# A change to a kernel

A Trainium2 kernel in Tile. Each change is traced through the code before it is run; then its result is given, and at the end why.

## The inputs

From the reference program:

~~~python
D_MODEL = 1024
BATCH = 1
SEQ = 2048
DEPTH = 2
DEC_BATCH = 8
DEC_SEQ = 4
PAST_LEN = 2048
PAGE_SIZE = 128
D_MIX = D_MODEL
HEAD_DIM = 64
ATT_WIDTH = D_MIX // 2
ATT_HEADS = ATT_WIDTH // HEAD_DIM
ATT_KV_HEADS = ATT_HEADS // 4
GROUP = ATT_HEADS // ATT_KV_HEADS
KV_WIDTH = ATT_KV_HEADS * HEAD_DIM
WINDOW = 128
ROPE_DIM = HEAD_DIM // 4
ROPE_THETA = 500000.0
DN_DK = 128
DN_DV = 128
DN_WIDTH = D_MIX - ATT_WIDTH
DN_HEADS = DN_WIDTH // DN_DV
DN_CONV_CH = DN_HEADS * (2 * DN_DK + DN_DV)
CONV_W = 4
CHUNK = 64
N_IN = 2 * ATT_WIDTH + 2 * KV_WIDTH + DN_CONV_CH + DN_WIDTH + 2 * DN_HEADS
EPS = 1e-6
kernel_name = 'hybrid_swa_sink_gated_delta_step'
F32 = jnp.float32
_drawn_inputs = setup_inputs
def setup_inputs(seed: int = 0) -> dict:
    key = jax.random.key(seed)
    ks = jax.random.split(key, 20)
    wb = min(WINDOW, PAST_LEN)
    nrm = jax.random.normal
    x_prompt = nrm(ks[0], (BATCH, SEQ, D_MODEL), F32)
    x_sample = nrm(ks[1], (DEC_BATCH, DEC_SEQ, D_MODEL), F32)
    cache_win_k = nrm(ks[2], (DEPTH, DEC_BATCH, wb, ATT_KV_HEADS, HEAD_DIM), F32)
    cache_win_v = nrm(ks[3], (DEPTH, DEC_BATCH, wb, ATT_KV_HEADS, HEAD_DIM), F32)
    state_conv = nrm(ks[4], (DEPTH, DEC_BATCH, CONV_W - 1, DN_CONV_CH), F32)
    state_delta = 0.1 * nrm(ks[5], (DEPTH, DEC_BATCH, DN_HEADS, DN_DK, DN_DV), F32)
    norm_g = 1.0 + 0.02 * nrm(ks[6], (DEPTH, D_MODEL), F32)
    w_in = nrm(ks[7], (DEPTH, D_MODEL, N_IN), F32) * (D_MODEL ** -0.5)
    q_norm_g = 1.0 + 0.02 * nrm(ks[8], (DEPTH, HEAD_DIM), F32)
    k_norm_g = 1.0 + 0.02 * nrm(ks[9], (DEPTH, HEAD_DIM), F32)
    sinks = 0.5 * nrm(ks[10], (DEPTH, ATT_HEADS), F32)
    conv_w = nrm(ks[11], (DEPTH, CONV_W, DN_CONV_CH), F32) * (CONV_W ** -0.5)
    a_log = jnp.log(jax.random.uniform(ks[12], (DEPTH, DN_HEADS), F32, 1.0, 16.0))
    dt = jnp.exp(jax.random.uniform(ks[13], (DEPTH, DN_HEADS), F32, math.log(1e-3), math.log(1e-1)))
    dt_bias = dt + jnp.log(-jnp.expm1(-dt))
    dn_norm_g = 1.0 + 0.02 * nrm(ks[14], (DEPTH, DN_DV), F32)
    w_out = nrm(ks[15], (DEPTH, D_MIX, D_MODEL), F32) * (D_MIX ** -0.5)
    return {'x_prompt': x_prompt, 'x_sample': x_sample, 'cache_win_k': cache_win_k,
            'cache_win_v': cache_win_v, 'state_conv': state_conv, 'state_delta': state_delta,
            'norm_g': norm_g, 'w_in': w_in, 'q_norm_g': q_norm_g, 'k_norm_g': k_norm_g,
            'sinks': sinks, 'conv_w': conv_w, 'a_log': a_log, 'dt_bias': dt_bias,
            'dn_norm_g': dn_norm_g, 'w_out': w_out}
def setup_inputs(seed=0):
    import zlib
    import numpy as np
    out = dict(_drawn_inputs(seed))
    spreads = {}
    factors = {'q_norm_g': 32.147, 'sinks': 200.0, 'dn_norm_g': 5.034}
    for name, (base, spread) in spreads.items():
        noise = np.random.default_rng([zlib.crc32(name.encode()), seed]).standard_normal(out[name].shape)
        drawn = base * np.exp(spread * noise) if base else spread * noise
        out[name] = __import__('jax').numpy.asarray(drawn.astype(out[name].dtype))
    for name, factor in factors.items():
        out[name] = (out[name] * factor).astype(out[name].dtype)
    return out
~~~

## The kernel

This version passes the check below. Parts that the changes do not touch are left out, as marked.

~~~python
from contextlib import ExitStack, nullcontext
from types import SimpleNamespace
import numpy as np
import concourse.bass as bass
import concourse.tile as tile
from concourse import mybir
from concourse._compat import with_exitstack
F32 = mybir.dt.float32
F32R = mybir.dt.float32r
BF16 = mybir.dt.bfloat16
I32 = mybir.dt.int32
AF = mybir.ActivationFunctionType
ALU = mybir.AluOpType
AX = mybir.AxisListType
P = 128
D = 1024
SEQ = 2048
DEPTH = 2
NB_S = 8
LS = 4
TS = NB_S * LS
PAST = 2048
HD = 64
WIN = 128
DC = 1536
EPS = 1e-6
T = 512
NG = SEQ // T
NT = T // P
W0C = 264
NEG = -1.0e30
LOG1P_C = [1.0 / (2 * n + 1) for n in range(8)]
BLOCKS = [(True, 0), (True, 1), (False, 0), (True, 2), (True, 3), (True, 4), (True, 5), (False, 1), (True, 6), (True, 7)]
Z_KQV = (W0C, W0C + 1024, W0C + 1536)
Z_AQ, Z_DG, Z_AG = W0C + 512, W0C + 2048, W0C + 2560
C_ID, C_U, C_SU, C_SL = 0, 128, 256, 384
C_END = 512
W = dict(k1=4, pre0=13, pre1=19, q0=17, q1=31, inv0=20, inv1=41, invv=-3, att0=23, att1=46, qk0=36, qk1=38, sc0=44, sc1=52, sa0=-4, sa1=17, sp0=7, sp1=26, sh0=60, shd=8, shl=10, wla=4, wraw=3, xn0=2, xn1=8, sla=3, md0=53, md1=55, ma0=45)
R3 = 3 * TS
S_COS, S_SIN, S_U, S_B, S_TRI, S_STR, S_BM = 0, 16, 32, 128, 224, 256, 288
S_END = 296
def _constants():
    i = np.arange(P)
    c = np.zeros((P, C_END), np.float32)
    c[:, C_ID:C_ID + P] = np.eye(P, dtype=np.float32)
    c[:, C_U:C_U + P] = i[:, None] <= i[None, :]
    c[:, C_SU:C_SU + P] = i[None, :] > i[:, None]
    c[:, C_SL:C_SL + P] = i[None, :] < i[:, None]
    tri = np.where(i[:, None] <= i[None, :], 0.0, NEG)
    half = 8
    inv = np.power(np.float32(500000.0), -np.arange(half, dtype=np.float32) / np.float32(half)).astype(np.float32)
    def tables(pos):
        ang = pos.astype(np.float32)[:, None] * inv[None, :]
        co, si = np.cos(ang), np.sin(ang)
        return np.concatenate([co, co], 1), np.concatenate([-si, si], 1)
    rot = np.zeros((NG, P, 2, NT, 16), np.float32)
    for b in range(SEQ // P):
        co, si = tables(b * P + i)
        rot[b // NT, :, 0, b % NT], rot[b // NT, :, 1, b % NT] = co, si
    s = np.zeros((R3, S_END), np.float32)
    t = np.arange(TS)
    co, si = tables(PAST + t % LS)
    same = (t[:, None] // LS) == (t[None, :] // LS)
    for i in range(3):
        r = slice(i * TS, (i + 1) * TS)
        s[r, S_COS:S_COS + 16] = co
        s[r, S_SIN:S_SIN + 16] = si
        for j in range(3):
            s[r, S_U + j * TS:S_U + (j + 1) * TS] = same & (t[:, None] <= t[None, :])
            s[r, S_B + j * TS:S_B + (j + 1) * TS] = same
        s[r, S_TRI:S_TRI + TS] = np.where(same & (t[:, None] <= t[None, :]), 0.0, NEG)
        s[r, S_STR:S_STR + TS] = same & (t[:, None] < t[None, :])
        s[r, S_BM:S_BM + NB_S] = (t[:, None] // LS) == np.arange(NB_S)[None, :]
    row = np.arange(P)
    b4, l = row // 32, row % 4
    m = np.full((P, 2, 160), NEG, np.float32)
    for b2 in range(2):
        m[:, b2, :WIN] = np.where(np.arange(WIN)[None, :] > l[:, None], 0.0, NEG)
        ok = ((b2 * 4 + b4)[:, None] == (t // LS)[None, :]) & ((t % LS)[None, :] <= l[:, None])
        m[:, b2, WIN:] = np.where(ok, 0.0, NEG)
# ... lines 81 to 87 left out
def run(gen):
    while True:
        try:
            next(gen)
        except StopIteration as e:
            return e.value
class Tasks:
    def __init__(self):
        self.t = []
        self.at = 0
    def add(self, gen, n, s, e):
        self.t.append([gen, n, s, e, 0])
    def step(self):
        self.at += 1
        for x in self.t:
            gen, n, s, e, done = x
            if self.at > s:
                want = n if self.at >= e else n * (self.at - s) // (e - s)
                while x[4] < want:
                    next(gen, None)
# ... lines 108 to 113 left out
def hybrid_kernel(ctx, tc, a):
    nc = tc.nc
    V, A, G, PE = nc.vector, nc.scalar, nc.gpsimd, nc.tensor
    def pool(name, bufs=1, space=None):
        kw = {} if space is None else {"space": space}
        return ctx.enter_context(tc.tile_pool(name=name, bufs=bufs, **kw))
    cp = pool("cp")
# ... lines 121 to 131 left out
    def f4(shape, dt=F32, name="f4"):
        return f4p.tile(shape, dt, tag="f4", name=name, bufs=5)
    def f2(shape, dt=F32, name="f2"):
        return f2p.tile(shape, dt, tag="f2", name=name, bufs=9)
    def g8(shape, name):
        return gp.tile(shape, F32, tag="g8", name=name, bufs=3)
    def mmt(shape):
        return ps_mm.tile(shape, F32, tag="mm", name="mm")
    def xt_(shape):
        return ps_x.tile(shape, F32, tag="x", name="px")
    def smt(shape, nm, bufs=2):
        return sm.tile(shape, F32, tag=nm, name=nm, bufs=bufs)
    dma = nc.sync.dma_start
    cst = cp.tile([P, C_END], F32, name="cst")
# ... lines 146 to 148 left out
    ones = cp.tile([P, P], F32, name="ones")
    identb = cp.tile([P, P], BF16, name="identb")
    tsb = cp.tile([P, P + 16], BF16, name="tsb")
    trib, selb = tsb[:, 0:P], tsb[:, P:]
    cs_s = cp.tile([R3, S_END], F32, name="cs_s")
    junk = cp.tile([P, P], BF16, name="junk")
    negc = cp.tile([P, 1], F32, name="negc")
    def rsqrt(out, x):
        n, m = x.shape
        t = sm.tile([P, 16], F32, tag="rs_t", name="rs_t", bufs=2)[:n, :m]
        V.tensor_scalar(t.bitcast(I32), x.bitcast(I32), 1, None, op0=ALU.logical_shift_right)
        V.tensor_scalar(out.bitcast(I32), t.bitcast(I32), -1, 0x5F3759DF, op0=ALU.mult, op1=ALU.add)
        for _ in range(3):
            V.scalar_tensor_tensor(t, out, -0.5, x, op0=ALU.mult, op1=ALU.mult)
            V.tensor_mul(t, t, out)
            V.scalar_tensor_tensor(out, t, 1.5, out, op0=ALU.add, op1=ALU.mult)
    def silu2(out, z, n, m):
        th = f2([P, m], name="th")
        A.activation(th[:n], z, AF.Tanh, scale=0.5)
        V.scalar_tensor_tensor(out, th[:n], 1.0, z, op0=ALU.add, op1=ALU.mult)
    kT = gp.tile([P, 4, (NT + 1) * P], F32R, tag="kT", name="kT", bufs=1)
    y1 = dr.tile([NG, 8, P, T], F32, name="y1")
    ys1 = dr.tile([TS, D], F32, name="ys1")
    def pieces_of(l):
        for k in range(8):
            yield a["w0"][l, :, k:k + 1, :], False
        for feat, b in BLOCKS:
            if feat:
                for i in range(4):
                    yield a["wf"][l, b, :, 2 * i:2 * i + 2, :], False
            else:
                for k in range(8):
                    yield a["wt"][l, b, :, k:k + 1, :], False
# ... lines 182 to 184 left out
    def pieces():
        for l in range(DEPTH):
            stash = []
            for gi in range(NG):
                for n, (src, out) in enumerate(pieces_of(l)):
                    if gi == 0:
                        kk, m = src.shape[1:]
                        stash.append(dr.tile([P, 2, kk, m], F32, name=f"hl{l}_{n}"))
                    yield src, stash[n], gi == 0, gi == 0 or (gi == 2 and out)
    wsrc = pieces()
    wready = []
    def fetch(first=False):
        while len(wready) < W["wla"]:
# ... lines 198 to 201 left out
            with nullcontext() if first else tc.high_priority():
                raw = None
                if whole:
                    raw = wp.tile([P, kk, m], F32, tag="raw", name="raw", bufs=W["wraw"])
                    dma(raw, src)
                hl = wp.tile([P, 2, kk, m], F32R, tag="hl", name="hl", bufs=W["wla"] + 1)
                if split:
                    A.copy(hl[:, 0], raw)
                    G.tensor_sub(hl[:, 1], raw, hl[:, 0].bitcast(F32))
                else:
                    dma(hl.bitcast(F32), half)
            wready.append([hl[:, 0], hl[:, 1], raw, False, (half, hl.bitcast(F32)) if split else None])
    def getw():
        fetch()
        w = wready.pop(0)
        if w[4]:
            dma(*w[4])
        return w
    PASSES = ((0, 0), (0, 1), (1, 0))
    tk = Tasks()
    def layer(l):
        L = SimpleNamespace(l=l)
        def lt(shape, nm, src=None):
            t = lp.tile(shape, F32, tag=nm, name=nm, bufs=1)
            if src is not None:
                dma(t, src)
            return t
        L.x_in, L.xs_in = (a["x_prompt"], a["x_sample"]) if l == 0 else (y1, ys1)
        L.y_out, L.ys_out = (y1, ys1) if l == 0 else (a["y_prompt"], a["y_sample"])
        L.g8 = smt([P, 8], "g8")
        dma(L.g8, a["norm_g"][l])
# ... lines 233 to 246 left out
        V.tensor_scalar(L.dngh, dng, 0.5, None, op0=ALU.mult)
        L.halo = lt([P, 12, 3], "halo")
        V.memset(L.halo, 0.0)
        L.S = gp.tile([P, 4, P], F32, tag="S", name="S", bufs=2)
        V.memset(L.S, 0.0)
        L.vt = None
        L.zs = dr.tile([TS, 3336], F32, name=f"zs{l}")
        L.xxs = dr.tile([NB_S, 7, DC], F32, name=f"xxs{l}")
        dma(L.xxs[:, 0:3, :], a["state_conv"][l])
        yield
    def x_norm(L, gi, out, first=False):
        xs = []
        for i in range(4):
            x = f4([P, 2, T], name="x")
            dma(x, L.x_in[gi, 2 * i:2 * i + 2].rearrange("k p t -> p k t"))
            xs += [x[:, 0], x[:, 1]]
        yield
        for k in range(8):
            sq = f2([P, T], name="xsq")
            A.activation(sq, xs[k], AF.Square)
            if k == 0:
                acc = sq
            else:
                V.tensor_add(acc, acc, sq)
            if k % 2:
# ... lines 272 to 279 left out
        R = xt_([P, T])
        for tt in range(NT):
            PE.matmul(R[:, tt * P:(tt + 1) * P], rs[:, tt:tt + 1].to_broadcast([P, P]), ident, start=True, stop=True)
        if not first:
            pr, R = R, f2([P, T], name="R")
            A.copy(R, pr)
        out += [xs, R]
        yield
    def x_scale(L, kh, x, out):
        xT = tp_.tile([P, 2, 4, T], F32R, tag="T", name="xT", bufs=2)
        out.append(xT)
        xs, R = x
        for i in range(4):
            k = 4 * kh + i
            V.scalar_tensor_tensor(xs[k], xs[k], L.g8[:, k:k + 1], R, op0=ALU.mult, op1=ALU.mult)
            A.copy(xT[:, 0, i], xs[k])
            V.tensor_sub(xT[:, 1, i], xs[k], xT[:, 0, i].bitcast(F32))
            yield
    def sx_stage(L, out):
        xst = f4([TS, D], name="xst")
        dma(xst, L.xs_in)
        yield
        ss, rs = smt([TS, 1], "sxss"), smt([TS, 1], "sxrs")
        A.activation(f2([TS, D], BF16, name="xsq"), xst, AF.Square, accum_out=ss)
# ... lines 304 to 306 left out
        V.tensor_scalar(xst, xst, rs, None, op0=ALU.mult)
        yield
        sT = wk.tile([P, 8, TS], F32, tag="sT", name="sxT", bufs=1)
        pt = xt_([P, 8, TS])
        for k in range(8):
            PE.transpose(pt[:, k, :], xst[:, k * P:(k + 1) * P], ident[:TS, :TS])
        V.tensor_mul(sT, pt, L.g8.unsqueeze(2).to_broadcast([P, 8, TS]))
        out.append(sT)
        yield
    def head_norm_rope(x, n, gain, cos, sin):
        _, aa, bb, _ = x.shape
        m = aa * bb
        xf = x.rearrange("p a b d -> p (a b) d")
        sq = f4([P, m, HD], name="sq")
        A.activation(sq[:n], xf, AF.Square)
        ss = smt([P, 16], "qss")
# ... lines 323 to 325 left out
        rsqrt(r[:n, :m], ss[:n, :m])
        V.tensor_mul(xf, xf, r[:n, :m].unsqueeze(2).to_broadcast([n, m, HD]))
        if gain is not None:
            V.tensor_mul(xf, xf, gain[:n].unsqueeze(1).to_broadcast([n, m, HD]))
        tt = f2([P, 2, 16, 16], name="rope")
        t1, t2 = (tt[:n, i, :m].rearrange("p (a b) d -> p a b d", a=aa) for i in range(2))
        V.tensor_mul(t1, x[:, :, :, 0:16], cos.unsqueeze(2).to_broadcast([n, aa, bb, 16]))
        V.tensor_mul(t2[:, :, :, 0:8], x[:, :, :, 8:16], sin[:, :, 0:8].unsqueeze(2).to_broadcast([n, aa, bb, 8]))
        V.tensor_mul(t2[:, :, :, 8:16], x[:, :, :, 0:8], sin[:, :, 8:16].unsqueeze(2).to_broadcast([n, aa, bb, 8]))
        V.tensor_add(x[:, :, :, 0:16], t1, t2)
    def gates(L, ba, n, c):
# ... lines 337 to 339 left out
        x = smt([P, c, 4], "sx")
        V.tensor_add(x[:n], ba[:n, :, 4:8], L.dtb[:n].unsqueeze(1).to_broadcast([n, c, 4]))
        u = smt([P, c, 4], "su")
        V.scalar_tensor_tensor(u[:n], x[:n], -1.0, x[:n], op0=ALU.mult, op1=ALU.max)
# ... lines 344 to 361 left out
    def delta_out(po, rq, rq2, gate, on, n):
        m = po.shape[1]
        so = smt([P, 4], "so")[:n, :m]
        for h in range(m):
            A.activation(junk[:n], po[:n, h], AF.Square, accum_out=so[:, h:h + 1])
        V.tensor_mul(so, so, rq2)
        V.tensor_scalar(so, so, EPS, None, op0=ALU.add)
        ro = smt([P, 4], "ro")[:n, :m]
        rsqrt(ro, so)
        V.tensor_mul(ro, ro, rq)
        for h in range(m):
            V.scalar_tensor_tensor(on[:n, h], po[:n, h], ro[:, h:h + 1], gate[:n, h], op0=ALU.mult, op1=ALU.mult)
    def qscale(ss, n, m):
        rq = smt([P, 16], "rq")[:n, :m]
        rsqrt(rq, ss)
        V.tensor_scalar(rq, rq, P ** -0.5, None, op0=ALU.mult)
        rq2 = smt([P, 16], "rq2")[:n, :m]
        V.scalar_tensor_tensor(rq2, rq, 1.0 / P, rq, op0=ALU.mult, op1=ALU.mult)
        return rq, rq2
    def kscale(ss, b2, n, m):
        cc = smt([P, 16], "cc")[:n, :m]
        V.reciprocal(cc, ss)
        V.scalar_tensor_tensor(cc, cc, 0.5, b2, op0=ALU.mult, op1=ALU.mult)
        sqv = smt([P, 16], "sqv")[:n, :m]
        rsqrt(sqv, ss)
        V.scalar_tensor_tensor(sqv, sqv, 0.5, ss, op0=ALU.mult, op1=ALU.mult)
        return cc, sqv
    def block(X, n, kpp, feat, consume, sg=None, every=1):
        na = n // P if feat else NT
        pss = [mmt([P, T] if feat else [P, n]) for _ in range(na)]
        for i in range(8 // kpp):
            w = getw()
# ... lines 394 to 396 left out
            for u in range(na):
                us = slice(u * P, (u + 1) * P)
                for kk in range(kpp):
                    k = kpp * i + kk
                    for q, (xh, wh) in enumerate(PASSES):
                        xx, ww = X(k)[:, xh], w[wh][:, kk]
                        lhs, rhs = (ww[:, us], xx) if feat else (xx[:, us], ww)
                        PE.matmul(pss[u], lhs, rhs, start=(k == 0 and q == 0), stop=(k == 7 and q == 2))
                if i == 8 // kpp - 1:
                    consume(u, pss[u])
            if sg is not None:
                for x in wready[:W["sla"]]:
                    sg.step(x)
            if i % every == every - 1:
                tk.step()
    class SampleProducts:
        def __init__(self, sT, blocks):
            self.gen = self.run(sT, blocks)
            next(self.gen)
        def step(self, piece):
            if not piece[3] and piece[2] is not None:
                piece[3] = True
                try:
                    self.gen.send(piece[2])
                except StopIteration:
                    pass
        def run(self, sT, blocks):
            raw = yield
            for n, kpp, consume in blocks:
# ... lines 426 to 428 left out
                for i in range(8 // kpp):
# ... lines 430 to 434 left out
                    if i == 8 // kpp - 1:
                        zt = f2([TS, n], name="zt")
                        for p in range(parts):
                            zp = zt[:, p * m:(p + 1) * m]
                            A.copy(zp, pz[TS * p:TS * p + TS])
                            if kpp == 2:
                                V.tensor_add(zp, zp, pz[TS * (2 + p):TS * (3 + p)])
                        consume(zt)
                    raw = yield
    def sample_projections(L, sT):
        zcol = [0]
        def zstore(zt):
            n = zt.shape[1]
            dma(L.zs[:, zcol[0]:zcol[0] + n], zt)
            zcol[0] += n
        return SampleProducts(sT, [(W0C, 1, zstore)] + [(256, 2, zstore) if feat else (512, 1, zstore) for feat, _ in BLOCKS])
    def group(L, gi, xT, sg):
        l, halo, convw = L.l, L.halo, L.convw
        t0, at0 = gi * T, tk.at
        g = {}
        def add(gen, n, s, e):
            tk.add(gen, n, at0 + s, at0 + e)
        def proj(n, kpp, feat, consume, every=1):
            block(lambda k: xT[k // 4][:, :, k % 4], n, kpp, feat, consume, sg, every)
        g["ba"] = smt([P, NT, 8], "ba")
        if gi > 0:
            V.tensor_copy(kT[:, :, 0:P], kT[:, :, NT * P:].bitcast(F32))
        vts = [L.vt]
        kall = f2([P, NT, 2, HD], name="kall")
        rot = smt([P, 2, NT, 16], "rot")
        dma(rot, a["const_r"][gi])
        cos, sin = rot[:, 0], rot[:, 1]
        NC = NT * 4
        cosq, sinq = smt([P, NT, 16], "cosq", 1), smt([P, NT, 16], "sinq", 1)
        def gain(s, n):
            return L.qkg[:, 1, s:s + n].unsqueeze(1).to_broadcast([P, NT, n])
        V.tensor_mul(cosq, cos, gain(0, 16))
        V.tensor_mul(sinq[:, :, 0:8], sin[:, :, 0:8], gain(8, 8))
        V.tensor_mul(sinq[:, :, 8:16], sin[:, :, 8:16], gain(0, 8))
        def kv_consume(tt, ps):
            A.copy(kall[:, tt], ps[:, 0:128])
            vt = wk.tile([P, P], F32, tag="vt", name="vt", bufs=6)
            V.tensor_copy(vt, ps[:, 128:256])
            V.tensor_copy(g["ba"][:, tt, :], ps[:, 256:264])
            vts.append(vt)
        def k_task():
            head_norm_rope(kall, P, L.qkg[:, 0], cos, sin)
            if gi == NG - 1:
                dma(a["p_win_k"][l, 0], kall[:, NT - 1])
                dma(a["p_win_v"][l, 0].rearrange("t k d -> t (k d)"), vts[NT])
# ... lines 485 to 495 left out
        def gate_task():
# ... lines 497 to 501 left out
            for i in (0, 2, 3):
                V.tensor_copy(gx[:, i, 0:NC], gf)
            pt = xt_([P, P])
            PE.matmul(pt, gx.rearrange("p a b -> p (a b)"), umat, start=True, stop=True)
            G3 = g["G3"] = sm.tile([P, P], BF16, tag="G3", name="G3", bufs=2)
# ... lines 507 to 512 left out
            yield
            pg = xt_([P, 2, NC])
            PE.matmul(pg[:, 0], umat, gf, start=True, stop=True)
            PE.matmul(pg[:, 1], ones, gf, start=True, stop=True)
            GG = smt([P, 2, NC], "GG")
            V.tensor_copy(GG, pg)
            nG = g["nG"] = smt([P, NC], "nG")
            V.tensor_scalar(nG, GG[:, 0], -1.0, None, op0=ALU.mult)
            eG = g["eG"] = smt([P, NC], "eG")
            A.activation(eG, GG[:, 0], AF.Exp)
            neG = g["neG"] = smt([P, NC], "neG")
            V.tensor_scalar(neG, eG, -1.0, None, op0=ALU.mult)
            ekd = g["ekd"] = smt([P, NC], "ekd")
            V.tensor_sub(ekd, GG[:, 1], GG[:, 0])
            A.activation(ekd, ekd, AF.Exp)
            gl = g["gl"] = smt([P, NC], "gl")
            A.activation(gl, GG[:, 1], AF.Exp)
            yield
        def q_task(qhs):
            for hb in range(2):
                head_norm_rope(qhs[hb], P, None, cosq, sinq)
                yield
            g["q"] = []
            for tt in range(NT):
                q = gp.tile([P, 4, 2, P], F32R, tag="q", name="q", bufs=5)
                pt = xt_([P, 4, P])
                for j in range(4):
                    PE.transpose(pt[:, j], qhs[j // 2][:, tt, 2 * (j % 2):2 * (j % 2) + 2, :].rearrange("p a d -> p (a d)"),
                                 ident)
                for kv in range(2):
                    r, o = (slice(HD * s, HD * s + HD) for s in (kv, 1 - kv))
                    A.copy(q[r, :, kv], pt[r])
                    V.tensor_sub(q[o, :, kv], pt[r], q[r, :, kv].bitcast(F32))
                g["q"].append(q)
                yield
        def att_task():
            g["m0"] = []
            up = supper.bitcast(I32).unsqueeze(1).to_broadcast([P, 2, P])
            def scores(tt, jp, Pt):
                head = gi == 0 and tt == 0
                c0 = P if head else 0
                sps = [xt_([P, 2, 2 * P]) for _ in range(2)]
                for jj in range(2):
# ... lines 556 to 560 left out
                for kv in range(2):
                    s = Pt[:, kv, 2 * jp:2 * jp + 2]
                    A.copy(s, sps[kv][:, :, P:])
                    V.copy_predicated(s, up, negc.unsqueeze(1).to_broadcast([P, 2, P]) if head else sps[kv][:, :, 0:P])
            def softmax(Pt):
                mx = smt([P, 2, 4], "mx")
# ... lines 567 to 584 left out
                for kv in range(2):
                    V.tensor_mul(Pt[:, kv], Pt[:, kv], rd[:, 4 * kv:4 * kv + 4].unsqueeze(2).to_broadcast([P, 4, P]))
            def turn(tt, Pt, kv, PT):
                pt = xt_([P, 4, P])
                for j in range(4):
                    PE.transpose(pt[:, j, :], Pt[:, kv, j], ident)
                for kb in range(1 if gi == 0 and tt == 0 else 0, 2):
                    ptt = PT[kv, kb] = f2([P, 4, P], name="PT")
                    V.tensor_mul(ptt, pt, (umat if kb else slower).unsqueeze(1).to_broadcast([P, 4, P]))
            def values(tt, PT):
                head = gi == 0 and tt == 0
                po = xt_([P, T])
                for kb in range(1 if head else 0, 2):
                    for kv in range(2):
                        PE.matmul(po[kv * HD:kv * HD + HD, :], vts[tt + kb][:, kv * HD:kv * HD + HD],
                                  PT[kv, kb].rearrange("p a b -> p (a b)"), start=(kb == 0 or head), stop=(kb == 1))
                if tt % 2 == 0:
                    g["m0"].append(gp.tile([P, 2, 4, P], F32, tag="q", name="m0", bufs=5))
                A.copy(g["m0"][tt // 2][:, tt % 2], po.rearrange("p (a b) -> p a b", a=4))
            last = None
            for tt in range(NT + 1):
                if tt < NT:
                    Pt = f4([P, 2, 4, P], name="Pt")
                    scores(tt, 0, Pt)
                    yield
# ... lines 610 to 622 left out
        KQ = gp.tile([P, 4, 2, T], F32, tag="KQ", name="KQ", bufs=1)
        def conv_tile(ft, ps, dest):
            A.activation(dest, ps, AF.Copy, scale=convw[:, ft, 3:4])
            for d in range(1, 4):
                w = convw[:, ft, 3 - d:4 - d]
                V.scalar_tensor_tensor(dest[:, d:], ps[:, 0:T - d], w, dest[:, d:], op0=ALU.mult, op1=ALU.add)
                V.scalar_tensor_tensor(dest[:, 0:d], halo[:, ft, 3 - d:3], w, dest[:, 0:d], op0=ALU.mult, op1=ALU.add)
            V.tensor_copy(halo[:, ft, :], ps[:, T - 3:T])
            silu2(dest, dest, P, T)
        def pre_task():
            ssk = smt([P, NC], "ssk")
            cc = g["cc"] = smt([P, NC], "cck")
            ck = smt([P, NC], "ck")
            Kd = g["Kd"] = g8([P, NT, 4, P], "Kd")
            AK = g["AK"] = gp.tile([P, NC, 2, P], F32, tag="AK", name="AK", bufs=1)
            ad = g["ad"] = dr.tile([NC, 4, 32, 32], F32, tag="ad", name="ad", bufs=2)
            for c in range(NT):
                cs = slice(c * P, (c + 1) * P)
                c4 = slice(4 * c, 4 * c + 4)
                pk = xt_([P, 4, P])
                for h in range(4):
                    PE.transpose(pk[:, h], KQ[:, h, 0, cs], ident)
                for h in range(4):
                    A.activation(junk, pk[:, h], AF.Square, accum_out=ssk[:, 4 * c + h:4 * c + h + 1])
                V.tensor_scalar(ssk[:, c4], ssk[:, c4], 4 * EPS, None, op0=ALU.add)
                V.reciprocal(cc[:, c4], ssk[:, c4])
                V.scalar_tensor_tensor(cc[:, c4], cc[:, c4], 0.5, g["b2"][:, c4], op0=ALU.mult, op1=ALU.mult)
                V.tensor_mul(ck[:, c4], cc[:, c4], g["ekd"][:, c4])
                V.tensor_mul(Kd[:, c], pk, ck[:, c4].unsqueeze(2).to_broadcast([P, 4, P]))
                pgr = xt_([P, 4, P])
                for h in range(4):
                    PE.matmul(pgr[:, h], selb[:, 4 * c + h:4 * c + h + 1].to_broadcast([P, P]), g["G3"], start=(h == 0),
                              stop=False, skip_group_check=True)
                    PE.matmul(pgr[:, h], identb, trib, start=False, stop=(h == 3), skip_group_check=True)
                for h in range(4):
                    ch = 4 * c + h
                    A.activation(AK[:, ch, 1], pgr[:, h], AF.Exp, bias=g["nG"][:, ch:ch + 1])
                yield
                pa = xt_([P, 4, P])
                for h in range(4):
                    PE.matmul(pa[:, h], KQ[:, h, 0, cs], KQ[:, h, 0, cs], start=True, stop=True)
                for h in range(4):
                    ch = 4 * c + h
                    V.scalar_tensor_tensor(AK[:, ch, 0], pa[:, h], cc[:, ch:ch + 1], AK[:, ch, 1], op0=ALU.mult,
                                           op1=ALU.mult)
                for bq in range(4):
                    b = slice(32 * bq, 32 * bq + 32)
                    dma(ad[4 * c:4 * c + 4, bq].rearrange("h j i -> j h i"), AK[b, 4 * c:4 * c + 4, 0, b])
                yield
            sqv = g["sqv"] = smt([P, NC], "sqvk")
            rsqrt(sqv, ssk)
            V.scalar_tensor_tensor(sqv, sqv, 0.5, ssk, op0=ALU.mult, op1=ALU.mult)
        def inv_task():
            AK, ad = g["AK"], g["ad"]
            nblk = NC * 4
            At = f4([P, 32, 32], name="At")
            Xh = f2([P, 32, 16], name="Xh")
            V.memset(Xh, 0.0)
            for hf in range(2):
                r = slice(nblk * hf, nblk * hf + nblk)
                dma(At[r], ad.rearrange("a b j i -> (a b) j i"))
                V.memset(Xh[r].rearrange("p a b -> p (a b)")[:, 16 * hf:512:33], 1.0)
            yield
            for j in range(31):
                n, m = 31 - j, j // 2 + 1
                E = V if j < W["invv"] else G
                pr = f2([P, n, m], name="pr")
                E.tensor_mul(pr, At[:, j, j + 1:].unsqueeze(2).to_broadcast([P, n, m]),
                             Xh[:, j, 0:m].unsqueeze(1).to_broadcast([P, n, m]))
                E.tensor_sub(Xh[:, j + 1:, 0:m], Xh[:, j + 1:, 0:m], pr)
                yield
            X = f4([nblk, 32, 32], name="X")
            for hf in range(2):
                A.copy(X[:, :, hf:32:2], Xh[nblk * hf:nblk * hf + nblk])
            xd = dr.tile([NC, 4, 32, 32], F32, tag="xd", name="xd", bufs=2)
            dma(xd.rearrange("a b i j -> (a b) i j"), X)
            Xd = f2([P, NC, 32], name="Xd")
            dma(Xd, xd.rearrange("a b i j -> (b i) a j"))
            Xc = f4([64, NC, 64], name="Xc")
            dma(Xc[0:32, :, 0:32], xd[:, 0].rearrange("a i j -> i a j"))
            dma(Xc[32:64, :, 32:64], xd[:, 1].rearrange("a i j -> i a j"))
            V.memset(Xc[0:32, :, 32:64], 0.0)
            yield
            for bq in range(4):
                b = slice(32 * bq, 32 * bq + 32)
                V.transpose(AK[b, :, 0, b], Xd[b])
            p1 = xt_([P, NC, 32])
            for ch in range(NC):
                for p in range(2):
                    r0, r1 = 64 * p, 64 * p + 32
                    PE.matmul(p1[r1:r1 + 32, ch], AK[r0:r0 + 32, ch, 0, r1:r1 + 32], Xd[r0:r0 + 32, ch], start=True,
                              stop=True, tile_position=(r0, r1))
            T1 = f2([P, NC, 32], name="T1")
            A.copy(T1[32:64], p1[32:64])
            V.tensor_copy(T1[96:128], p1[96:128])
            yield
            p2 = xt_([P, NC, 32])
            for ch in range(NC):
                for p in range(2):
                    r0, r1 = 64 * p, 64 * p + 32
                    y22 = AK[r1:r1 + 32, ch, 0, r1:r1 + 32]
                    PE.matmul(p2[r0:r0 + 32, ch], T1[r1:r1 + 32, ch], y22, start=True, stop=True, tile_position=(r1, r0))
                    if p == 0:
                        PE.matmul(p2[r1:r1 + 32, ch], y22, T1[r1:r1 + 32, ch], start=True, stop=True,
                                  tile_position=(r1, r1))
            for p in range(2):
                r0, r1 = 64 * p, 64 * p + 32
                V.tensor_scalar(AK[r0:r0 + 32, :, 0, r1:r1 + 32], p2[r0:r0 + 32], -1.0, None, op0=ALU.mult)
            A.mul(Xc[32:64, :, 0:32], p2[32:64], -1.0)
            yield
            T2 = f4([P, NC, 64], name="T2")
            def first(p3, ch, i):
                PE.matmul(p3[64:128, i], AK[0:64, ch, 0, 64:128], Xc[:, ch], start=True, stop=True, tile_position=(0, 64))
            def second(p4, ch, i):
                PE.matmul(p4[0:64, i], T2[64:128, ch], AK[64:128, ch, 0, 64:128], start=True, stop=True,
                          tile_position=(64, 0))
            nh = NC // 8
            for hf in range(nh + 1):
                p3 = xt_([P, 8, 64]) if hf < nh else None
                p4 = xt_([P, 8, 64]) if hf else None
                for i in range(8):
                    if hf:
                        second(p4, 8 * hf - 8 + i, i)
                    if hf < nh:
                        first(p3, 8 * hf + i, i)
                if hf < nh:
                    A.copy(T2[64:128, 8 * hf:8 * hf + 8], p3[64:128])
                if hf:
                    V.tensor_scalar(AK[0:64, 8 * hf - 8:8 * hf, 0, 64:128], p4[0:64], -1.0, None, op0=ALU.mult)
                yield
        def qk_task():
            AK = g["AK"]
            ssq = smt([P, NC], "ssq")
            for c in range(NT):
                cs = slice(c * P, (c + 1) * P)
# ... lines 758 to 765 left out
                for h in range(4):
                    ch = 4 * c + h
                    V.scalar_tensor_tensor(AK[:, ch, 1], pa[:, h], g["cc"][:, ch:ch + 1], AK[:, ch, 1],
                                           op0=ALU.mult, op1=ALU.mult)
                yield
            V.tensor_scalar(ssq, ssq, 4 * EPS, None, op0=ALU.add)
            g["rq"], g["rq2"] = qscale(ssq, P, NC)
        def v_consume(h, ps):
            vT = f2([P, T], name="vT")
            conv_tile(8 + h, ps, vT)
            pv = xt_([P, NT, P])
            for c in range(NT):
                PE.transpose(pv[:, c], vT[:, c * P:(c + 1) * P], ident)
            V.tensor_mul(g["vp"][:, :, h, :], pv,
                         g["sqv"].rearrange("p (c h) -> p c h", h=4)[:, :, h].unsqueeze(2).to_broadcast([P, NT, P]))
        def scan_task():
            AK, Kd, vp = g["AK"], g["Kd"], g["vp"]
            g["on"] = []
            for c in range(NT):
                S = L.S
                cs = slice(c * P, (c + 1) * P)
                c4 = slice(4 * c, 4 * c + 4)
                pks = xt_([P, 4, P])
                for h in range(4):
                    PE.matmul(pks[:, h], KQ[:, h, 0, cs], S[:, h], start=True, stop=True)
                Rr = f2([P, 4, P], name="R")
                for h in range(4):
                    V.scalar_tensor_tensor(Rr[:, h], pks[:, h], g["neG"][:, 4 * c + h:4 * c + h + 1], vp[:, c, h],
                                           op0=ALU.mult, op1=ALU.add)
                yield
                pqs = xt_([P, 4, P])
                for h in range(4):
                    PE.matmul(pqs[:, h], KQ[:, h, 1, cs], S[:, h], start=True, stop=True)
                oq = f2([P, 4, P], name="oq")
                for h in range(4):
                    A.activation(oq[:, h], pqs[:, h], AF.Copy, scale=g["eG"][:, 4 * c + h:4 * c + h + 1])
                pw = xt_([P, 4, P])
                for h in range(4):
                    PE.matmul(pw[:, h], AK[:, 4 * c + h, 0], Rr[:, h], start=True, stop=True)
                w = f2([P, 4, P], name="w")
                A.copy(w, pw)
                yield
                psu = xt_([P, 4, P])
                for h in range(4):
                    PE.matmul(psu[:, h], Kd[:, c, h], w[:, h], start=True, stop=True)
                S2 = L.S = gp.tile([P, 4, P], F32, tag="S", name="S", bufs=2)
                for h in range(4):
                    V.scalar_tensor_tensor(S2[:, h], S[:, h], g["gl"][:, 4 * c + h:4 * c + h + 1], psu[:, h],
                                           op0=ALU.mult, op1=ALU.add)
                yield
                po = xt_([P, 4, P])
                for h in range(4):
                    PE.matmul(po[:, h], AK[:, 4 * c + h, 1], w[:, h], start=True, stop=True)
                V.tensor_add(oq, oq, po)
                delta_out(oq, g["rq"][:, c4], g["rq2"][:, c4], g["dgate"][:, c].rearrange("p (h d) -> p h d", h=4), oq, P)
                g["on"].append(oq)
                yield
            if gi == NG - 1:
                dma(a["p_delta"][l, 0].rearrange("h k v -> k h v"), L.S)
        def mixd_task():
            mixD = g["mixD"] = tp_.tile([P, 2, 4, T], F32R, tag="T", name="mixD", bufs=2)
            for c in range(NT):
                pt = xt_([P, 4, P])
                for h in range(4):
                    PE.transpose(pt[:, h], g["on"][c][:, h], ident)
                dst = mixD[:, :, :, c * P:(c + 1) * P]
                A.activation(dst[:, 0], pt, AF.Copy, scale=L.dngh)
                V.scalar_tensor_tensor(dst[:, 1], pt, L.dngh, dst[:, 0].bitcast(F32), op0=ALU.mult, op1=ALU.subtract)
                yield
        def conv_state():
            ph = xt_([36, P])
            PE.transpose(ph, halo.rearrange("p a b -> p (a b)"), ident)
            hs = f2([36, P], name="hs")
            V.tensor_copy(hs, ph)
            for kind, off in ((0, 512), (1, 0), (2, 1024)):
                for h in range(4):
                    dma(a["p_conv"][l, 0][:, off + h * P:off + (h + 1) * P], hs[12 * kind + 3 * h:12 * kind + 3 * h + 3, :])
            yield
        proj(W0C, 1, False, kv_consume, 2)
        add(k_task(), 1, 4, W["k1"])
        add(gate_task(), 2, 4, 6)
        for hb in range(2):
            proj(256, 2, True, lambda u, ps: conv_tile(2 * hb + u, ps, KQ[:, 2 * hb + u, 0, :]))
        add(pre_task(), 9, W["pre0"], W["pre1"])
        qhs = [f4([P, NT, 4, HD], name="qh") for _ in range(2)]
        def q_consume(u, ps):
            for hb in range(2):
                A.copy(qhs[hb][:, u], ps[:, 256 * hb:256 * hb + 256].rearrange("p (a d) -> p a d", d=HD))
        proj(512, 1, False, q_consume)
        add(q_task(qhs), 6, W["q0"], W["q1"])
        add(inv_task(), 38, W["inv0"], W["inv1"])
        add(att_task(), 20, W["att0"], W["att1"])
        for hb in range(2):
            proj(256, 2, True, lambda u, ps: conv_tile(4 + 2 * hb + u, ps, KQ[:, 2 * hb + u, 1, :]))
        add(qk_task(), 4, W["qk0"], W["qk1"])
        g["vp"] = g8([P, NT, 4, P], "vp")
        for hb in range(2):
            proj(256, 2, True, lambda u, ps: v_consume(2 * hb + u, ps))
        if gi == NG - 1:
            add(conv_state(), 1, 38, 40)
        g["dgate"] = g8([P, NT, 4 * P], "dgate")
        add(scan_task(), 16, W["sc0"], W["sc1"])
        add(mixd_task(), 4, W["md0"], W["md1"])
        proj(512, 1, False, lambda u, ps: silu2(g["dgate"][:, u], ps, P, T))
        gts = {}
        def ag_consume(j, ps):
            gt = gts[j] = f2([P, T], name="gt")
            silu2(gt, ps, P, T)
        def mixa_task():
            mixA = g["mixA"] = tp_.tile([P, 2, 4, T], F32R, tag="T", name="mixA", bufs=2)
            for j in range(4):
                for hf in range(2):
                    cs = slice(hf * T // 2, (hf + 1) * T // 2)
                    m, gt = g["m0"][hf][:, :, j], gts[j][:, cs].rearrange("p (a b) -> p a b", a=2)
                    hi, lo = (mixA[:, s, j, cs].rearrange("p (a b) -> p a b", a=2) for s in range(2))
                    V.tensor_mul(m, m, gt)
                    A.copy(hi, m)
                    G.tensor_sub(lo, m, hi.bitcast(F32))
                if j == 1:
                    yield
            yield
        add(mixa_task(), 2, W["ma0"], 52)
        for hb in range(2):
            proj(256, 2, True, lambda u, ps: ag_consume(2 * hb + u, ps))
        L.vt = vts[NT]
        return g
    def out_proj(L, gi, g, smT):
        sg = None
        if smT is not None:
            yts = [f2([TS, T], name="yt") for _ in range(2)]
            for cb in range(2):
                dma(yts[cb], L.xs_in[:, cb * T:(cb + 1) * T])
            def sconsume(cb):
                def f(zt):
                    V.tensor_add(yts[cb], yts[cb], zt)
                    dma(L.ys_out[:, cb * T:(cb + 1) * T], yts[cb])
                return f
            sg = SampleProducts(smT, [(T, 1, sconsume(cb)) for cb in range(2)])
        for cb in range(2):
            xr = [f2([P, T], name="xr") for _ in range(4)]
            for u in range(4):
                dma(xr[u], L.x_in[gi, 4 * cb + u])
            def consume(u, ps):
                V.tensor_add(xr[u], ps, xr[u])
                dma(L.y_out[gi, 4 * cb + u], xr[u])
            block(lambda k: g["mixD" if k > 3 else "mixA"][:, :, k % 4], T, 1, True, consume, sg)
    us, bs = cs_s[:TS, S_U:S_U + R3], cs_s[:TS, S_B:S_B + R3]
    BM = cs_s[:, S_BM:S_BM + NB_S]
    def s1(shape, nm):
        return smt(shape, nm, 1)
    def sample_att(L):
        l, zs, n = L.l, L.zs, TS
        smT = L.smT = wk.tile([P, 8, TS], F32, tag="sT", name="smT", bufs=1)
        mask = f2([P, 2, 160], name="mask")
        dma(mask, a["const_m"])
        qk = f4([n, 10, HD], name="qks")
        dma(qk[:, 0:2, :], zs[:, 0:128].rearrange("t (a d) -> t a d", d=HD))
        dma(qk[:, 2:10, :], zs[:, Z_AQ:Z_AQ + 512].rearrange("t (a d) -> t a d", d=HD))
# ... lines 924 to 926 left out
        for i, part in ((0, qk[:, 0:2]), (1, qk[:, 2:10])):
            head_norm_rope(part.unsqueeze(1), n, L.qkg[:, i], cs_s[:n, S_COS:S_COS + 16].unsqueeze(1),
                           cs_s[:n, S_SIN:S_SIN + 16].unsqueeze(1))
            yield
        for src, dst, new in ((a["cache_win_k"], a["s_win_k"], qk[:n, 0:2, :]),
                              (a["cache_win_v"], a["s_win_v"], vn.rearrange("t (a d) -> t a d", d=HD))):
            dma(dst[l, :, 0:WIN - LS], src[l, :, LS:WIN])
            for b in range(NB_S):
                dma(dst[l, b, WIN - LS:WIN], new[b * LS:(b + 1) * LS])
        kc = f4([P, NB_S, P], name="kc")
        dma(kc, a["cache_win_k"][l].rearrange("b t k d -> t b (k d)"))
        vc = f4([P, NB_S, P], name="vc")
        dma(vc, a["cache_win_v"][l].rearrange("b t k d -> t b (k d)"))
        pt = xt_([P, 5, n])
# ... lines 941 to 950 left out
        yield
        kcT = f4([P, NB_S, P], name="kcT")
        for hb in range(2):
            pt = xt_([P, 4, P])
            for b in range(4):
                PE.transpose(pt[:, b], kc[:, 4 * hb + b], ident)
            A.copy(kcT[:, 4 * hb:4 * hb + 4], pt)
        yield
        pS = xt_([P, 2, 256])
# ... lines 960 to 967 left out
        V.tensor_reduce(nm, Ps, axis=AX.X, op=ALU.max)
        V.tensor_scalar(nm, nm, -0.125, L.nsink_s, op0=ALU.mult, op1=ALU.min)
        es = s1([P, 2], "ses")
        V.tensor_scalar(es, nm, L.sink_s, None, op0=ALU.add)
# ... lines 972 to 976 left out
        V.tensor_scalar(den, den, 2.0, None, op0=ALU.mult)
# ... lines 978 to 986 left out
        PsT = f2([P, 2, P], name="PsT")
        A.copy(PsT, pt)
        PnT = f2([n, 2, P], name="PnT")
        V.tensor_copy(PnT, pt2)
# ... lines 991 to 1019 left out
    def sample_pre(L):
# ... lines 1021 to 1028 left out
        for kind, off in kinds:
# ... lines 1030 to 1043 left out
            ys = wk.tile([P, 4, n], F32, tag="skqv", name="skqv", bufs=3)
# ... lines 1045 to 1056 left out
        GG = s1([R3, 2, 4], "sGG")
# ... lines 1058 to 1067 left out
        gb = s1([n, 4, NB_S], "sgb")
        V.tensor_mul(gb, gf[:n].unsqueeze(2).to_broadcast([n, 4, NB_S]), BM[:n].unsqueeze(1).to_broadcast([n, 4, NB_S]))
        pgl = xt_([P, 4 * NB_S])
        PE.matmul(pgl, ones[:n, :], gb.rearrange("p a b -> p (a b)"), start=True, stop=True)
# ... lines 1072 to 1074 left out
        for h in range(4):
            PE.matmul(pgr[:, h], gf[:n, h:h + 1].to_broadcast([n, n]), us[:, 0:n], start=True, stop=True)
        dec = L.dec = s1([n, 4, n], "sdec")
        V.tensor_add(dec, pgr, cs_s[:n, S_TRI:S_TRI + n].unsqueeze(1).to_broadcast([n, 4, n]))
        for h in range(4):
            A.activation(dec[:, h], dec[:, h], AF.Exp, bias=nG[:n, h:h + 1])
# ... lines 1081 to 1083 left out
        for i in range(2):
            sq = f2([P, 4, 3, n], name="ssq")
            A.activation(sq, L.kqv[i].unsqueeze(2).to_broadcast([P, 4, 3, n]), AF.Square)
            for h in range(4):
                PE.matmul(pss[:, i, h:h + 1], sq[:, h].rearrange("p a b -> p (a b)"), ones[:, 0:1], start=True, stop=True)
# ... lines 1089 to 1100 left out
    def sample_head(L, h):
# ... lines 1102 to 1105 left out
        r, o = hw[:, 0], hw[:n, 3:4]
        S0 = f4([P, NB_S, P], name="S0")
        dma(S0, a["state_delta"][l, :, h].rearrange("b k v -> k b v"))
        dg = f2([n, P], name="dgs")
# ... lines 1110 to 1117 left out
        for i in range(2):
            V.scalar_tensor_tensor(AKs[:, i], pa[:, i].unsqueeze(1).to_broadcast([n, 3, n]), L.scc[:n, hs],
                                   L.dec[:, h].unsqueeze(1).to_broadcast([n, 3, n]), op0=ALU.mult, op1=ALU.mult)
        V.tensor_mul(AKs[:, 0], AKs[:, 0], cs_s[:n, S_STR:S_STR + n].unsqueeze(1).to_broadcast([n, 3, n]))
        kq = f2([P, NB_S, 32], name="kq")
        G.memset(kq, 0.0)
        for i, y in enumerate((kT, qT)):
            V.tensor_copy(kq[:, :, LS * i:LS * i + LS], y.rearrange("p (b l) -> p b l", l=LS))
        kv3 = f2([P, 2, 3, n], name="kv3")
        A.copy(kv3[:, 0], kT.unsqueeze(1).to_broadcast([P, 3, n]))
        A.copy(kv3[:, 1], vT.unsqueeze(1).to_broadcast([P, 3, n]))
        yield
        pkq = xt_([P, 2, P])
# ... lines 1131 to 1133 left out
        kqs = f2([P, 2, P], name="kqs")
        A.copy(kqs, pkq)
        yield
        pt = xt_([P, 3, P])
# ... lines 1138 to 1147 left out
        kd3 = wk.tile([R3, P], F32R, tag="kd3", name="kd3", bufs=1)
# ... lines 1149 to 1162 left out
        w3 = wk.tile([R3, P], F32R, tag="w3", name="w3", bufs=1)
        V.tensor_copy(w3, w)
        V.tensor_sub(w3[2 * n:3 * n], w[2 * n:3 * n], w3[2 * n:3 * n].bitcast(F32))
        wbd = f4([R3, NB_S, P], F32R, name="wbd")
        V.tensor_mul(wbd, w3.bitcast(F32).unsqueeze(1).to_broadcast([R3, NB_S, P]),
                     BM.unsqueeze(2).to_broadcast([R3, NB_S, P]))
        yield
        for hb in range(2):
# ... lines 1171 to 1186 left out
    L = next(lgen)
# ... lines 1188 to 1208 left out
    for l in range(DEPTH):
        for gi in range(NG):
# ... lines 1211 to 1232 left out
            L = Ln
_OUTS = [
# ... lines 1235 to 1268 left out
def kernel(**inputs):
# ... lines 1270 to 1273 left out
    for name, v in _layout(inputs).items():
        arrays[f"in_{name}_dram"] = v
        aps[name] = nc.dram_tensor(f"in_{name}_dram", v.shape, mybir.dt.from_np(v.dtype), kind="ExternalInput").ap()
    for i, (name, shape) in enumerate(_OUTS):
        ap = nc.dram_tensor(f"out_{i}_dram", shape, F32, kind="ExternalOutput").ap()
# ... lines 1279 to 1288 left out
~~~

## The check

Each version is built for the chip and then run in the instruction-level simulator with its race detector on. The run must end, and the outputs must be finite and agree with the reference within bounds. A version can fail by a data race, a semaphore race, a deadlock, NaN or inf, wrong values, a read of memory that it has not written, or a refusal by the build. The simulator fills memory that was never written with NaN and refuses most reads of bytes that still belong to an earlier tile. Tile gives a tile its slot at its first write; tiles of one tag take their slots in the order in which the code first writes them, while other ready work may be reordered; a deadlock over slots is found when the kernel is built. The race detector takes semaphore waits and drains, with what follows from them, as order. Queue order serves between TensorE's matmuls and transposes, except in the row-tile case below; on another engine it does not order a compute instruction's write after an earlier compute instruction's read, whatever the distance. It also counts as data races, when nothing orders them, two engines on one PSUM bank and 32-partition quadrant, reads included; two matmuls from different row tiles of one tiling mode into one bank and quadrant; and two Pool instructions in which different Q7 cores both read or both write the same 16 partitions, the cores being counted from each operand's start partition. A wait on an engine's compute instruction covers its earlier compute instructions. Most reads of SBUF or PSUM bytes last written under another tensor's name are refused, padding included.

## Change 1, to the kernel above

~~~diff
--- before.py
+++ after.py
@@ -35,7 +35,9 @@
 Z_AQ, Z_DG, Z_AG = W0C + 512, W0C + 2048, W0C + 2560
 C_ID, C_U, C_SU, C_SL = 0, 128, 256, 384
 C_END = 512
-W = dict(k1=4, pre0=13, pre1=19, q0=17, q1=31, inv0=20, inv1=41, invv=-3, att0=23, att1=46, qk0=36, qk1=38, sc0=44, sc1=52, sa0=-4, sa1=17, sp0=7, sp1=26, sh0=60, shd=8, shl=10, wla=4, wraw=3, xn0=2, xn1=8, sla=3, md0=53, md1=55, ma0=45)
+W = dict(k1=4, pre0=13, pre1=19, q0=17, q1=30, ir0=20, ir1=((32,) + (27,) * 3), iv0=(36, 31, 31, 31), iv1=(41, 36, 36, 36), att0=23, att1=47,
+         qk0=29, qk1=35, sc0=(41,) * 4, sc1=52, sa0=-4, sa1=30, sp0=20, sp1=50, sh0=58, shd=11, shl=13, wla=4, wraw=3, xn0=2, xn1=8, sla=3,
+         md0=53, md1=55, ma0=45)
 R3 = 3 * TS
 S_COS, S_SIN, S_U, S_B, S_TRI, S_STR, S_BM = 0, 16, 32, 128, 224, 256, 288
 S_END = 296
@@ -672,9 +674,9 @@
             sqv = g["sqv"] = smt([P, NC], "sqvk")
             rsqrt(sqv, ssk)
             V.scalar_tensor_tensor(sqv, sqv, 0.5, ssk, op0=ALU.mult, op1=ALU.mult)
-        def inv_task():
-            AK, ad = g["AK"], g["ad"]
-            nblk = NC * 4
+        nblk = NC * 4
+        def inv_rows():
+            ad = g["ad"]
             At = f4([P, 32, 32], name="At")
             Xh = f2([P, 32, 16], name="Xh")
             V.memset(Xh, 0.0)
@@ -685,15 +687,17 @@
             yield
             for j in range(31):
                 n, m = 31 - j, j // 2 + 1
-                E = V if j < W["invv"] else G
                 pr = f2([P, n, m], name="pr")
-                E.tensor_mul(pr, At[:, j, j + 1:].unsqueeze(2).to_broadcast([P, n, m]),
+                G.tensor_mul(pr, At[:, j, j + 1:].unsqueeze(2).to_broadcast([P, n, m]),
                              Xh[:, j, 0:m].unsqueeze(1).to_broadcast([P, n, m]))
-                E.tensor_sub(Xh[:, j + 1:, 0:m], Xh[:, j + 1:, 0:m], pr)
+                G.tensor_sub(Xh[:, j + 1:, 0:m], Xh[:, j + 1:, 0:m], pr)
                 yield
-            X = f4([nblk, 32, 32], name="X")
+            X = g["X"] = f4([nblk, 32, 32], name="X")
             for hf in range(2):
-                A.copy(X[:, :, hf:32:2], Xh[nblk * hf:nblk * hf + nblk])
+                G.tensor_copy(X[:, :, hf:32:2], Xh[nblk * hf:nblk * hf + nblk])
+            yield
+        def inv_task():
+            AK, X = g["AK"], g["X"]
             xd = dr.tile([NC, 4, 32, 32], F32, tag="xd", name="xd", bufs=2)
             dma(xd.rearrange("a b i j -> (a b) i j"), X)
             Xd = f2([P, NC, 32], name="Xd")
@@ -853,7 +857,8 @@
                 A.copy(qhs[hb][:, u], ps[:, 256 * hb:256 * hb + 256].rearrange("p (a d) -> p a d", d=HD))
         proj(512, 1, False, q_consume)
         add(q_task(qhs), 6, W["q0"], W["q1"])
-        add(inv_task(), 38, W["inv0"], W["inv1"])
+        add(inv_rows(), 33, W["ir0"], W["ir1"][gi])
+        add(inv_task(), 6, W["iv0"][gi], W["iv1"][gi])
         add(att_task(), 20, W["att0"], W["att1"])
         for hb in range(2):
             proj(256, 2, True, lambda u, ps: conv_tile(4 + 2 * hb + u, ps, KQ[:, 2 * hb + u, 1, :]))
@@ -864,7 +869,7 @@
         if gi == NG - 1:
             add(conv_state(), 1, 38, 40)
         g["dgate"] = g8([P, NT, 4 * P], "dgate")
-        add(scan_task(), 16, W["sc0"], W["sc1"])
+        add(scan_task(), 16, W["sc0"][gi], W["sc1"])
         add(mixd_task(), 4, W["md0"], W["md1"])
         proj(512, 1, False, lambda u, ps: silu2(g["dgate"][:, u], ps, P, T))
         gts = {}
~~~

### Trace

1. The diff, hunk by hunk.
   - Constants: `q1` 31→30, `inv0/inv1` replaced by `ir0/ir1/iv0/iv1`, `att1` 46→47, `qk0/qk1` 36/38→29/35, `sc0` becomes a tuple of 41s, and `sa1`, `sp0`, `sp1`, `sh0`, `shd`, `shl` move. Only host issue order changes.
   - `inv_rows` takes over `At`, `Xh`, `pr` (tags f4, f2); `nblk = NC * 4` moves out one level.
   - The row loop uses `G` only (`invv=-3` had already chosen G for every j).
   - `X` (f4, 64 partitions, 4 KiB each) is kept as `g["X"]`, and its two copies move from `A.copy` to `G.tensor_copy`.
   - `inv_task` starts at `xd`. The two adds have 33 and 6 steps.
   - The scan start is indexed by `gi`.

2. Step counts. `inv_rows` yields once after loading, 31 times in the loop, and once after X: 33. `inv_task` yields once after `Xd`/`Xc`, once after T1, once after the `Xc` write, and `nh + 1 = 16 // 8 + 1 = 3` times: 6. Rows finish at 32 (gi=0) or 27; `inv_task` runs only when `at` exceeds 36 or 31. So `g["X"]` exists before it is read. `g["ad"]` is set by `pre_task`, which starts after 13, while rows start after 20. `W["invv"]` has no remaining printed reader.

3. Piece count: ba takes 8 pieces with `every=2`, so 4 steps; k blocks reach 12; q 20; the next feature blocks 28; v 36; dgate 44; ag 52.
   - `qk_task` starts after 29. Does it read `KQ[:, :, 1]` too early? Its conv writes are issued by step 28, so no.
   - `scan_task`: `want = 16 * (at - 41) // 11`. At 42 it is 1, at 43 it is 2, at 44 it is 4. The fourth advance calls `delta_out` with `g["dgate"][:, 0]`. The dgate block's `consume` calls precede the `tk.step()` of its last piece, which is step 44. The margin is one call, but the write precedes the read.
   - Scan's first use of `AK[..., 0]` as the inverse is on the second advance, step 43; `inv_task` ends at 41 or 36.
   - `g["rq"]` is set after the fourth yield of `qk_task`, while its add names 4. What finishes the generator lies in the omitted end of `Tasks`; this cannot be settled from print.

4. Attention. `q_task`: `6 * (at - 17) // 13` gives q[0] at 24, q[1] at 26, q[2] at 28, q[3] at 30. `att_task`: `20 * (at - 23) // 24` gives a first advance at 25. Then tt=1 starts at 27 and tt=2 at 33. Each q exists by then. `mixa_task` first advances at 49 with `2 * (at - 45) // 7`; m0 is complete by 47, gts 0 and 1 by 48, and gts 2 and 3 by 52. These close.

5. f4 slots (5). `X` now lives from about 27 to 32 (or 32 to 37), beside two `qhs`, `At` and `Pt`. `At` ends with row j=30, which needs no later f4 tile. `X` ends with `dma(xd..., X)`, which needs only X and xd. The printed chain has no cycle. The sample tasks now spread wider and also take f4 (`kc`, `vc`, `kcT`), but the driver that places them is left out, so no live count can be formed.

6. Operands of the new copies. `X[:, :, hf:32:2]` is [64,32,16] and `Xh[64*hf:64*hf+64]` is [64,32,16]. Both are SBUF fp32, so GpSimd may access them. hf=0 writes the even columns and hf=1 the odd, and all of X is written before the DMA reads it. Values equal the former ACT copy.

7. Which Q7 core touches what? For hf=0, input and output start at partition 0: core 0 reads 0–15 and core 3 reads 48–63. For hf=1, input starts at 64 and output at 0. Counted from each operand's start, core 0 reads 64–79 and writes 0–15, and core 3 reads 112–127 and writes 48–63. Every other printed Pool instruction starts at partition 0: the row ops over P, `G.tensor_sub(hl[:, 1], raw, ...)`, `G.tensor_sub(lo, m, ...)` and `G.memset(kq, 0.0)`. There core 4 serves 64–79. So on 64–127 the hf=1 copy reads with cores 0–3 what other Pool reads take with cores 4–7. As ACT copies, the same slices had no such question.

8. Is it ordered after the rows? Row j=30 writes `Xh[:, 31:, 0:16]` and both copies read it. Tile tracks that read-after-write, and a wait on that subtract covers the earlier row ops. The two copies write X with the same cores on the same partitions. Here the pair closes. The Trainium skill's GPSIMD page says consecutive Pool instructions are no barrier between the cores, so it takes a wait of this kind or an explicit drain to close it.

9. Is it ordered against other Pool work nearby? In gi=0 every weight piece is split: `A.copy(hl[:, 0], raw)`, then `G.tensor_sub(hl[:, 1], raw, hl[:, 0].bitcast(F32))`.
   - Rows end at step 32 of 52, so pieces are still being fetched around the copy, under `tc.high_priority()` except where `first` holds.
   - The subtract reads raw and hl, 128 partitions from 0: core 4 reads 64–79. Its inputs wait on ACT and, through raw, on the load DMA. It shares no bytes with X or Xh, so Tile has no data dependency from which to make a wait.
   - Could a slot wait do it? hl has `wla + 1 = 5` slots and raw has 3; reuse waits for readers and writers of older pieces. Those include matmuls and earlier Pool subtracts, which can all precede the copy. The first piece after the copy therefore gains nothing from them.
   - Could ACT carry the order? Formerly ACT made the X copy; now no ACT instruction waits on the copy until `inv_task` (after 36) sends X through xd. Pieces split between 32 and 36 have no such chain.
   Thus copy hf=1 and a neighbouring hl subtract are unordered, with different cores both reading partitions 64–79 through 112–127. The check counts that as a data race, by partition groups and not by bytes. Whether the builder adds an edge of its own for this is not shown.

10. For gi>0 no splitting runs in that window. `mixa_task`'s G subtract follows ACT and VectorE work that comes after `V.transpose(..., Xd)`, which waits on the xd DMA and so on the copy, if issue order holds. The exposure is mainly gi=0, in both layers.

11. Weighing. Task order, shapes, first writes and printed slots hold up. The one new access without a closing line is `G.tensor_copy(X[:, :, hf:32:2], Xh[64:128])`, which shifts partitions on Pool beside the unordered hl splits. It should be reported as a data race in the first group. A slot deadlock from the widened sample tasks remains possible but cannot be shown. A pass would need an unseen ordering edge, or a narrower count of the Pool clash.

Verdict before the run: it fails with a data race (chance of passing: 37 in 100).

### Result

The version passed the check.

## Why change 1 passed

A near version read memory that it had not written, or went out of bounds:

~~~text
RuntimeError: Attempt to read data for sbuf tensor dgate_5552 (id: 644) accessed memory that's potentially conflicting with
  - dgate_2207 (line 139, id: 273)
~~~

From that version to this one:

~~~diff
--- before.py
+++ after.py
@@ -37,5 +37,5 @@
 C_END = 512
 W = dict(k1=4, pre0=13, pre1=19, q0=17, q1=30, ir0=20, ir1=((32,) + (27,) * 3), iv0=(36, 31, 31, 31), iv1=(41, 36, 36, 36), att0=23, att1=47,
-         qk0=29, qk1=35, sc0=(41, 40, 40, 40), sc1=52, sa0=-4, sa1=30, sp0=20, sp1=50, sh0=58, shd=11, shl=13, wla=4, wraw=3, xn0=2, xn1=8, sla=3,
+         qk0=29, qk1=35, sc0=(41,) * 4, sc1=52, sa0=-4, sa1=30, sp0=20, sp1=50, sh0=58, shd=11, shl=13, wla=4, wraw=3, xn0=2, xn1=8, sla=3,
          md0=53, md1=55, ma0=45)
 R3 = 3 * TS
~~~

One printed margin with no step to spare is the scan's first use of the output gate. `g["dgate"]` is written only by the `silu2(g["dgate"][:, u], ps, P, T)` consumer. `block` calls that consumer for all four `u` on the block's last piece, before that piece's `tk.step()`, which is step 44 of the group. The scan's fourth advance runs `delta_out` on `g["dgate"][:, c]`.

With `sc0=(41,) * 4` the wanted count `16 * (at - 41) // 11` is 2 at step 43 and 4 at step 44, so the read is issued after the write.

The near version's 40 for the last three groups gives `16 * 3 // 12 = 4` at step 43. There `delta_out` is issued while the new `dgate` tile has no write, so the bytes still belong to an older tile. That fits the message: a read of `dgate_5552` conflicts with `dgate_2207`, an earlier tile of the same name. Which group it was is not printed; it is likely one with start 40.

The deciding rule comes from the code (host issue order) and the message: for most reads, the scan's read of `dgate` included, a tile must be written before it is read.

The trace in hindsight. Step 3 had the real risk right ("The margin is one call, but the write precedes the read"), and its counts hold. Step 9 went wrong: "Thus copy hf=1 and a neighbouring hl subtract are unordered, with different cores both reading partitions 64–79 through 112–127." The core counting stands, and that hazard is real on trn2. What was assumed is that the lack of a shared byte means the finished program has no ordering wait. Missing printed dependencies do not prove that, and the step itself admitted that an added edge "is not shown". Its claim that "no ACT instruction waits on the copy until `inv_task`" was not established either: `Xh` is an f2 tile, and an ACT-written f2 tile, such as a `th` or `vT`, that takes the slot `Xh` held must wait for the copy. The run reported no such clash, but does not name what ordered the pair, and settles nothing about the chip.

Step 11 then ranked this possible race above step 3's exact count. The constants and `block` already showed that step 44 was met exactly, and that a start of 40 would miss it.

To carry over. When a task's start is moved in a step schedule, compute the step at which each advance runs and compare it with the step whose consumer first writes the tile it reads, including whether that consumer runs before the step call.
